# A change to a kernel

A Trainium2 kernel in Tile. Each change is traced through the code before it is run; then its result is given, and at the end why.

## The inputs

From the reference program:

~~~python
D_MODEL = 1024
BATCH = 1
SEQ = 512
DEPTH = 2
N_MEM = 256
HEAD_DIM = 64
MIX_WIDTH = D_MODEL
MEM_HEADS = 4
MEM_WIDTH = MEM_HEADS * HEAD_DIM
MAIN_WIDTH = MIX_WIDTH - MEM_WIDTH
SB_HEADS = MAIN_WIDTH // HEAD_DIM
CONV_WIDTH = 3
D_FF = -(-8 * D_MODEL // (3 * 256)) * 256
N_A_LAYERS = DEPTH // 2
N_B_LAYERS = DEPTH - N_A_LAYERS
BLOCK_Q = 128
EPS = 1e-6
kernel_name = "shortconv_stickbreaking_yoco_hybrid"
_drawn_inputs = setup_inputs
def setup_inputs(seed: int = 0) -> dict:
    key = jax.random.key(seed)
    ks = jax.random.split(key, 16)
    f32 = jnp.float32
    def nrm(k, shape, fan_in):
        return jax.random.normal(k, shape, f32) * (fan_in ** -0.5)
    def gain(k, shape):
        return jnp.ones(shape, f32) + 0.02 * jax.random.normal(k, shape, f32)
    x = jax.random.normal(ks[0], (BATCH, SEQ, D_MODEL), f32)
    mem = jax.random.normal(ks[1], (BATCH, N_MEM, D_MODEL), f32)
    return {
        "x": x,
        "mem": mem,
        "mix_norm": gain(ks[2], (DEPTH, D_MODEL)),
        "a_in": nrm(ks[3], (N_A_LAYERS, D_MODEL, 3 * MAIN_WIDTH + MEM_WIDTH), D_MODEL),
        "conv_w": nrm(ks[4], (N_A_LAYERS, CONV_WIDTH, MAIN_WIDTH), CONV_WIDTH),
        "b_in": nrm(ks[5], (N_B_LAYERS, D_MODEL, MAIN_WIDTH + MEM_WIDTH), D_MODEL),
        "kv_norm": gain(ks[6], (D_MODEL,)),
        "w_kv_shared": nrm(ks[7], (D_MODEL, 2 * MAIN_WIDTH), D_MODEL),
        "w_mem_kv": nrm(ks[8], (DEPTH, D_MODEL, 2 * MEM_WIDTH), D_MODEL),
        "w_o": nrm(ks[9], (DEPTH, MIX_WIDTH, D_MODEL), MIX_WIDTH),
        "ffn_norm": gain(ks[10], (DEPTH, D_MODEL)),
        "w_gate": nrm(ks[11], (DEPTH, D_MODEL, D_FF), D_MODEL),
        "w_up": nrm(ks[12], (DEPTH, D_MODEL, D_FF), D_MODEL),
        "w_down": nrm(ks[13], (DEPTH, D_FF, D_MODEL), D_FF),
        "mem_norm": gain(ks[14], (D_MODEL,)),
        "final_norm": gain(ks[15], (D_MODEL,)),
    }
def setup_inputs(seed=0):
    import zlib
    import numpy as np
    out = dict(_drawn_inputs(seed))
    spreads = {}
    factors = {'kv_norm': 19.279, 'ffn_norm': 3.429, 'mem_norm': 8.0, 'final_norm': 8.218}
    for name, (base, spread) in spreads.items():
        noise = np.random.default_rng([zlib.crc32(name.encode()), seed]).standard_normal(out[name].shape)
        drawn = base * np.exp(spread * noise) if base else spread * noise
        out[name] = __import__('jax').numpy.asarray(drawn.astype(out[name].dtype))
    for name, factor in factors.items():
        out[name] = (out[name] * factor).astype(out[name].dtype)
    return out
~~~

## The kernel

This version passes the check below.

~~~python
import heapq
from contextlib import ExitStack
import concourse.bass as bass
import concourse.tile as tile
from concourse import mybir
from concourse.masks import make_identity
from concourse._compat import with_exitstack
F32 = mybir.dt.float32
F32R = mybir.dt.float32r
BF16 = mybir.dt.bfloat16
AF = mybir.ActivationFunctionType
ALU = mybir.AluOpType
AX = mybir.AxisListType
P = 128
D = 1024
S = 512
NT = S // P
KT = D // P
M = 256
NM = M // P
HD = 64
MAIN = 768
MEMW = 256
PAIRS = MAIN // P
CONV = 3
EPS = 1e-6
SCALE = 0.125
A_B, A_U, A_Q, A_C = 0, MAIN, 2 * MAIN, 2 * MAIN + MEMW
HI, LO = 0, 1
A_BUFS = 25
W_BUFS = 9
RAW_BUFS = 2
T_BUFS = 9
BIG_BUFS = 2
FF_GROUPS = ((0, 4), (4, 8), (8, 11))
SEVEN = FF_GROUPS[:2]
TAIL = 3
WARM = 18
STICK_PACE = 4900
MEM_PACE = 12000, 10000
TURN_PACE = 600
LAG_OUT = 8000
LAG_OUT_LATE = 6000
LAG_DOWN = 8000
LAG_MEM = 6000
LAG_NEXT = 3000
LAG_SECOND = 3000
TURN_AFTER = 2
SUM_AFTER = 5
class Lanes:
    def __init__(self):
        self.now = 0
        self.heap = []
        self.n = 0
        self.live = set()
    def spawn(self, gen, after=0):
        self.n += 1
        self.live.add(gen)
        heapq.heappush(self.heap, (self.now + after, self.n, gen))
        return gen
    def step(self, gen):
        try:
            return next(gen)
        except StopIteration:
            self.live.discard(gen)
            return None
    def pump(self):
        while self.heap and self.heap[0][0] <= self.now:
            due, n, gen = heapq.heappop(self.heap)
            wait = self.step(gen)
            if wait is not None:
                heapq.heappush(self.heap, (max(due + wait, self.now - 2000), n, gen))
    def finish(self, *gens):
        for gen in gens:
            while gen in self.live:
                self.step(gen)
        self.heap = [e for e in self.heap if e[2] in self.live]
        heapq.heapify(self.heap)
    def until(self, gen, ready):
        while not ready():
            assert gen in self.live
            self.step(gen)
@with_exitstack
def trunk(ctx: ExitStack, tc: tile.TileContext, x, x_t, mem, mem_t, by_partition, a_in, b_in,
          w_kv_shared, w_mem_kv, w_o, w_gate, w_up, w_down, final_norm, out):
    nc = tc.nc
    lanes = Lanes()
    const = ctx.enter_context(tc.tile_pool(name="const", bufs=1))
    wpool = ctx.enter_context(tc.tile_pool(name="wpool", bufs=2))
    apool = ctx.enter_context(tc.tile_pool(name="apool", bufs=A_BUFS))
    tpool = ctx.enter_context(tc.tile_pool(name="tpool", bufs=T_BUFS))
    small = ctx.enter_context(tc.tile_pool(name="small", bufs=8))
    ps = ctx.enter_context(tc.tile_pool(name="ps", bufs=4, space=bass.MemoryType.PSUM))
    def slot(shape, dtype, name):
        return apool.tile(shape, dtype, tag="a", name=name)
    def t2(shape, dtype, name):
        return tpool.tile(shape, dtype, tag="t2", name=name)
    def acc(name):
        return ps.tile([P, 512], F32, tag="acc", name=name, bufs=4)
    def att(name):
        return ps.tile([P, 512], F32, tag="att", name=name, bufs=4)
    def mm(dst, a, b, start, stop):
        nc.tensor.matmul(dst, a, b, start=start, stop=stop)
        n = 1
        for d in dst.shape[1:]:
            n *= d
        lanes.now += n
    def transpose(dst, src, idn):
        keep(nc.tensor.transpose(dst, src, idn))
        lanes.now += P
    ordered = [True]
    def keep(ins):
        if ordered[0]:
            tc.keep_in_program_order(ins)
    def hi_of(dst, src):
        keep(nc.scalar.activation(dst, src, AF.Copy))
    def lo_of(dst, src, hi):
        keep(nc.vector.tensor_tensor(dst, src, hi.bitcast(F32), ALU.subtract))
    nw = [0]
    def raw_tile(shape):
        nw[0] += 1
        return wpool.tile(shape, F32, tag="raw", name=f"raw{nw[0]}", bufs=RAW_BUFS)
    def big_tile(shape, dtype, name):
        return wpool.tile(shape, dtype, tag="big", name=name, bufs=BIG_BUFS)
    def split(raw, nk, n):
        nw[0] += 1
        h = wpool.tile([P, nk, n], F32R, tag="w", name=f"wh{nw[0]}", bufs=W_BUFS)
        l = wpool.tile([P, nk, n], F32R, tag="w", name=f"wl{nw[0]}", bufs=W_BUFS)
        hi_of(h, raw)
        lo_of(l, raw, h)
        return h, l
    def load_cols(w, c0, parts=1):
        raw = raw_tile([P, KT, 256])
        n = 256 // parts
        for i in range(parts):
            nc.sync.dma_start(raw[:, :, i * n:(i + 1) * n],
                              w[:, c0 + i * n:c0 + (i + 1) * n].rearrange("(k p) c -> p k c", p=P))
        return raw
    def cols(w, c0, raw=None):
        raw = load_cols(w, c0) if raw is None else raw
        return [lambda h=h: split(raw[:, :, h * P:(h + 1) * P], KT, P) for h in range(2)]
    def rows(w, pieces, c0, n):
        for i in range(0, len(pieces), 2):
            two = pieces[i:i + 2]
            nk = len(two[0])
            raw = raw_tile([P, 2 * nk, n])
            if len(two) == 2 and two[1][0] == two[0][-1] + 1:
                spans = [(0, two[0] + two[1])]
            else:
                spans = [(j * nk, kts) for j, kts in enumerate(two)]
            for at, kts in spans:
                nc.sync.dma_start(raw[:, at:at + len(kts), :],
                                  w[kts[0] * P:(kts[-1] + 1) * P, c0:c0 + n].rearrange("(k p) c -> p k c", p=P))
            for j, kts in enumerate(two):
                yield kts, split(raw[:, j * nk:j * nk + len(kts), :], len(kts), n)
    xt = [const.tile([P, D], F32, name=f"x{t}") for t in range(NT)]
    def load_x(t):
        nc.sync.dma_start(xt[t], x[0, t * P:(t + 1) * P, :])
    ident = const.tile([P, P], F32, name="ident")
    make_identity(nc, ident)
    minus_half = const.tile([P, 1], F32, name="minus_half")
    nc.gpsimd.memset(minus_half, -0.5)
    p_cols = const.tile([P, 66], F32, name="p_cols")
    nc.scalar.dma_start(p_cols, by_partition)
    g_mix = [p_cols[:, 0:8], p_cols[:, 8:16]]
    g_ffn = [p_cols[:, 16:24], p_cols[:, 24:32]]
    g_kv, cw, g_mem = p_cols[:, 32:40], p_cols[:, 40:58], p_cols[:, 58:66]
    first_x = [slot([P, 2, S], F32, f"xt{g}") for g in range(KT // 2)]
    first_w = [raw_tile([P, 4, 512]) for _ in range(2)]
    def first_of(k, n):
        return first_x[k // 2][:, k % 2:k % 2 + n, :], first_w[k // 4][:, k % 4:k % 4 + n, :]
    for k, n, queue in ((0, 1, nc.scalar), (1, 1, nc.scalar), (2, 2, nc.sync), (4, 2, nc.sync), (6, 2, nc.sync)):
        fx, fw = first_of(k, n)
        some = slice(k * P, (k + n) * P)
        nc.sync.dma_start(fx, x_t[some, :].rearrange("(k p) t -> p k t", p=P))
        queue.dma_start(fw, a_in[0, some, A_Q:A_Q + 512].rearrange("(k p) c -> p k c", p=P))
    for t in range(NT):
        load_x(t)
    warm = att("warm")
    for i in range(WARM):
        transpose(warm[:, i % 4 * P:(i % 4 + 1) * P], ident, ident)
    def load_table(func, after):
        nc.scalar.activation(small.tile([P, 1], F32, tag="table", name=f"table_{func}"), after, func)
    def sum_tile(name):
        return small.tile([P, 2], F32, tag="ss", name=f"ss_{name}")
    def square_sum(ss, xrow, hf, name, dve=False):
        row = xrow[:, hf * 512:(hf + 1) * 512]
        junk = tpool.tile([P, 512], BF16, tag="junk", name=f"junk_{name}{hf}", bufs=2)
        if dve:
            keep(nc.vector.scalar_tensor_tensor(junk, row, 1.0 / D, row, ALU.mult, ALU.mult,
                                                accum_out=ss[:, hf:hf + 1]))
        else:
            keep(nc.scalar.activation(junk, row, AF.Square, scale=1.0 / 32.0, accum_out=ss[:, hf:hf + 1]))
    def rstd_of(ss, name, r=None):
        m = small.tile([P, 1], F32, tag="ms", name=f"ms_{name}")
        keep(nc.vector.tensor_scalar(m, ss[:, 0:1], ss[:, 1:2], EPS, ALU.add, ALU.add))
        r = small.tile([P, 1], F32, tag="rstd", name=f"rstd_{name}") if r is None else r
        nc.gpsimd.tensor_tensor(r, m, minus_half, ALU.pow)
        return r
    class Feat:
        def __init__(self, name, width):
            self.per = 1024 // width
            self.name = name
            self.t = [[slot([P, self.per, width], F32R, f"{name}{hl}{g}")
                       for g in range(KT // self.per)] for hl in "hl"]
        def at(self, kt, hl, lo, hi):
            return self.t[hl][kt // self.per][:, kt % self.per, lo:hi]
    class Normed:
        def __init__(self, into, lag, paired=False):
            self.into, self.lag, self.paired = into, lag, paired
            self.name = into[0][0].name
            self.xn = {}
            self.chains = []
        def add(self, t, src, r):
            xn = slot([P, D], F32, f"xn_{self.name}{t}")
            keep(nc.vector.tensor_scalar(xn[:, 0:512], src[:, 0:512], r, None, ALU.mult))
            keep(nc.scalar.activation(xn[:, 512:D], src[:, 512:D], AF.Copy, scale=r))
            self.xn[t] = xn
            if t % 2:
                after = self.lag + (LAG_SECOND if t > 1 else 0)
                self.chains.append([lanes.spawn(g, after + i * LAG_NEXT)
                                    for i, g in enumerate(self.turn(t // 2))])
        def turn(self, tp):
            two = [self.xn.pop(2 * tp + u) for u in range(2)]
            banks = []
            def split(i, g):
                feat, gain = self.into[i]
                parts = []
                for j in range(2):
                    k = 2 * g + j
                    parts.append([feat.at(k, hl, tp * 256, (tp + 1) * 256) for hl in (HI, LO)]
                                 + [banks[g][:, j * 256:(j + 1) * 256], gain[:, k:k + 1]])
                for group in ([parts] if self.paired else [[p] for p in parts]):
                    for h, _, src, gc in group:
                        keep(nc.scalar.activation(h, src, AF.Copy, scale=gc))
                    for h, l, src, gc in group:
                        keep(nc.vector.scalar_tensor_tensor(l, src, gc, h.bitcast(F32), ALU.mult, ALU.subtract))
            def first():
                for g in range(KT // 2):
                    b = att(f"tr_{self.name}{tp}{g}")
                    banks.append(b)
                    for j in range(2):
                        for u in range(2):
                            transpose(b[:, (2 * j + u) * P:(2 * j + u + 1) * P],
                                      two[u][:, (2 * g + j) * P:(2 * g + j + 1) * P], ident)
                    split(0, g)
                    if g < KT // 2 - 1:
                        yield TURN_PACE
            def other(i):
                for g in range(KT // 2):
                    split(i, g)
                    yield TURN_PACE
            return [first()] + [other(i) for i in range(1, len(self.into))]
    def three(dst, a, b, first, last):
        mm(dst, a(HI), b(HI), first, False)
        mm(dst, a(HI), b(LO), False, False)
        mm(dst, a(LO), b(HI), False, last)
    def by_feature(dst, w, feat, lo, hi):
        for k in range(KT):
            three(dst, lambda hl: w[hl][:, k, :], lambda hl: feat.at(k, hl, lo, hi), k == 0, k == KT - 1)
            lanes.pump()
    class Opening:
        def __init__(self, make, first, second):
            self.make = make
            self.first, self.second = first, second
        def prepare(self):
            self.gets = self.first() + self.second()
            self.w = [get() for get in self.gets[:2]]
        def run(self, feat, chains):
            banks = []
            for s0, s1, need in ((0, 256, chains[0]), (256, 512, chains[1])):
                lanes.finish(need[0])
                for i in range(4):
                    if i == len(self.w):
                        self.w.append(self.gets[i]())
                    if i == len(banks):
                        banks.append(self.make(i))
                    by_feature(banks[i][:, s0:s1], self.w[i], feat, s0, s1)
            return banks
    def by_token(w, pieces, c0, n, lhs, ntok, name, done, tail=1):
        banks = [acc(f"{name}{t}") for t in range(ntok)]
        got = []
        nk = sum(len(p) for p in pieces)
        at = 0
        for i, (kts, wp) in enumerate(rows(w, pieces, c0, n)):
            got.append((at, kts, wp))
            at += len(kts)
            if i >= len(pieces) - tail and i != len(pieces) - 1:
                continue
            for t in range(ntok):
                for a, ks, (wh, wl) in got:
                    for j, k in enumerate(ks):
                        three(banks[t][:, :n], lambda hl: lhs(k, hl, t), lambda hl: (wh, wl)[hl][:, j, :],
                              a + j == 0, a + j == nk - 1)
                        lanes.pump()
                if i == len(pieces) - 1:
                    done(t, banks[t])
            got = []
    def normed(t, src, into, name, dve):
        ss = sum_tile(name)
        for hf in range(2):
            square_sum(ss, src, hf, name, dve[hf])
        into.add(t, src, rstd_of(ss, name))
    hmix = Feat("hmix0", S)
    wide = [[None] * (KT // 2) for _ in "hl"]
    def parts_x(k, lo_only=False):
        fx = first_of(k, 1)[0][:, 0, :]
        h, l, g = hmix.at(k, HI, 0, S), hmix.at(k, LO, 0, S), g_mix[0][:, k:k + 1]
        if k == 0 and not lo_only:
            keep(nc.vector.tensor_scalar(h, fx, g, None, ALU.mult))
        elif not lo_only:
            keep(nc.scalar.activation(h, fx, AF.Copy, scale=g))
        return lambda: keep(nc.vector.scalar_tensor_tensor(l, fx, g, h.bitcast(F32), ALU.mult, ALU.subtract))
    def parts_w(k, n):
        g = k // 2
        if k % 2 == 0:
            for hl in (HI, LO):
                wide[hl][g] = wpool.tile([P, 2, 512], F32R, tag="w", name=f"wf{'hl'[hl]}{g}", bufs=W_BUFS)
        h, l = [wide[hl][g][:, k % 2:k % 2 + n, :] for hl in (HI, LO)]
        fw = first_of(k, n)[1]
        hi_of(h, fw)
        lo_of(l, fw, h)
    banks = [acc(f"pa{i}") for i in range(4)]
    def first_mm(i, k, a, b):
        mm(banks[i], wide[a][k // 2][:, k % 2, i * P:(i + 1) * P], hmix.at(k, b, 0, S),
           (k, a, b) == (0, HI, HI), (k, a, b) == (KT - 1, HI, LO))
    for k in range(2):
        low = parts_x(k)
        parts_w(k, 1)
        low()
        for a, b in ((HI, HI), (LO, HI), (HI, LO)):
            for i in range(4):
                first_mm(i, k, a, b)
    for g in range(1, KT // 2):
        low = parts_x(2 * g)
        parts_w(2 * g, 2)
        low()
        parts_x(2 * g + 1)()
        if g == 1:
            for k in (2, 3):
                for a, b in ((HI, HI), (LO, HI), (HI, LO)):
                    for i in range(4):
                        first_mm(i, k, a, b)
    ordered[0] = False
    u_raw = load_cols(a_in[0], A_U)
    memt = [slot([P, D], F32, f"mem{m}") for m in range(NM)]
    for m in range(NM):
        nc.sync.dma_start(memt[m], mem[0, m * P:(m + 1) * P, :])
    mem_x = [slot([P, 4, M], F32, f"memx{g}") for g in range(2)]
    for g in range(2):
        nc.sync.dma_start(mem_x[g], mem_t[g * 512:(g + 1) * 512, :].rearrange("(k p) t -> p k t", p=P))
    rx = const.tile([P, NT], F32, name="rx")
    scales = big_tile([P, 4, S], F32, "scales")
    r_row, r2_row, r_all = (scales[:, i, :] for i in range(3))
    nc.gpsimd.memset(r_all, 1.0)
    ssx = [sum_tile(f"x{t}") for t in range(NT)]
    for t in range(NT):
        for hf in range(2):
            square_sum(ssx[t], xt[t], hf, f"x{t}", hf == 1)
        rstd_of(ssx[t], f"x{t}", rx[:, t:t + 1])
        part = r_all[:, t * P:(t + 1) * P]
        nc.vector.tensor_scalar(part, part, rx[:, t:t + 1], None, ALU.mult)
    for i in range(4):
        for k in range(KT // 2, KT):
            for a, b in ((HI, HI), (LO, HI), (HI, LO)):
                first_mm(i, k, a, b)
    row = att("tr_r")
    for t in range(NT):
        transpose(row[:, t * P:(t + 1) * P], r_all[:, t * P:(t + 1) * P], ident)
    nc.scalar.activation(r_row, row, AF.Copy)
    nc.scalar.activation(r2_row, row, AF.Square)
    memT = Feat("memT", M)
    rm = const.tile([P, NM], F32, name="rm")
    rm_row, rm_all = scales[:, 3, 0:M], scales[:, 3, M:2 * M]
    nc.gpsimd.memset(rm_all, 1.0)
    def memory():
        for m in range(NM):
            ss = sum_tile(f"m{m}")
            for hf in range(2):
                square_sum(ss, memt[m], hf, f"m{m}")
            rstd_of(ss, f"m{m}", rm[:, m:m + 1])
            part = rm_all[:, m * P:(m + 1) * P]
            nc.vector.tensor_scalar(part, part, rm[:, m:m + 1], None, ALU.mult)
            yield TURN_PACE
        for k in range(KT):
            h, l = memT.at(k, HI, 0, M), memT.at(k, LO, 0, M)
            src, g = mem_x[k // 4][:, k % 4, :], g_mem[:, k:k + 1]
            nc.scalar.activation(h, src, AF.Copy, scale=g)
            nc.vector.scalar_tensor_tensor(l, src, g, h.bitcast(F32), ALU.mult, ALU.subtract)
            yield TURN_PACE
        b = att("tr_rm")
        for m in range(NM):
            transpose(b[:, m * P:(m + 1) * P], rm_all[:, m * P:(m + 1) * P], ident)
        nc.scalar.activation(rm_row, b[:, :M], AF.Copy)
    remembered = lanes.spawn(memory(), LAG_MEM)
    def queries(b, name):
        q = slot([P, 2, S], F32R, name)
        for hh in range(2):
            r = hh * HD
            own, other = slice(r, r + HD), slice(HD - r, P - r)
            nc.scalar.activation(q[own, hh, :], b[own, :], AF.Copy, scale=SCALE)
            nc.vector.scalar_tensor_tensor(q[other, hh, :], b[own, :], SCALE, q[own, hh, :].bitcast(F32),
                                           ALU.mult, ALU.subtract)
        return q
    def keys(b, kd, kl):
        for hh in range(2):
            r = hh * HD
            own, other = slice(r, r + HD), slice(HD - r, P - r)
            hi_of(kd[own, hh, :], b[own, :])
            hi_of(kd[other, hh, :], b[own, :])
            lo_of(kl[own, hh, :], b[own, :], kd[own, hh, :])
    def scores_of(dst, q, hh, t, kd, kl):
        mm(dst, q[:, hh, t * P:(t + 1) * P], kd, True, False)
        mm(dst, q[:, hh, t * P:(t + 1) * P], kl, False, True)
    def zero_rows(kl):
        for hh in range(2):
            nc.gpsimd.memset(kl[HD - hh * HD:P - hh * HD, hh, :].bitcast(F32), 0.0)
    def mem_kv(layer):
        mk = []
        mv = slot([P, 2, 4, 2, HD], F32R, f"mv{layer}")
        w = w_mem_kv[layer]
        for c, get in enumerate(cols(w, 0)):
            b = acc(f"mk{layer}{c}")
            by_feature(b[:, :M], get(), memT, 0, M)
            k = slot([P, 4, M], F32R, f"mk{layer}{c}")
            zero_rows(k[:, 2:4, :])
            kf = t2([P, M], F32, f"mkf{layer}{c}")
            nc.vector.tensor_tensor(kf, b[:, :M], rm_row, ALU.mult)
            keys(kf, k[:, 0:2, :], k[:, 2:4, :])
            mk.append(k)
        def done(t, b):
            src = b[:, :MEMW].rearrange("p (h d) -> p h d", h=4)
            h = mv[:, t, :, HI, :]
            nc.scalar.activation(h, src, AF.Copy, scale=rm[:, t:t + 1])
            nc.vector.scalar_tensor_tensor(mv[:, t, :, LO, :], src, rm[:, t:t + 1], h.bitcast(F32),
                                           ALU.mult, ALU.subtract)
        by_token(w, [[0, 1, 2, 3], [4, 5, 6, 7]], MEMW, MEMW,
                 lambda k, hl, t: memT.at(k, hl, t * P, (t + 1) * P), NM, f"mv{layer}", done)
        return mk, mv
    def stacked_pv(pv, r, yf, name):
        tmp = t2([P, S], F32, f"pv_{name}")
        nc.scalar.activation(tmp[r:r + HD, :], pv[HD:P, :], AF.Copy)
        nc.vector.tensor_tensor(yf[r:r + HD, :], pv[0:HD, :], tmp[r:r + HD, :], ALU.add)
    def split_y(yf, name):
        y = slot([P, 2, S], F32R, name)
        hi_of(y[:, HI, :], yf)
        lo_of(y[:, LO, :], yf, y[:, HI, :])
        return y
    def mem_attention(qs, layer, ys, pace):
        mk, mv = mkv[layer]
        prob, pT, yfs = {}, {}, {}
        def scores(head, tp):
            pair, nm = head // 2, f"{layer}{head}{tp}"
            sc = att(f"sc{nm}")
            for u in range(2):
                t = 2 * tp + u
                scores_of(sc[:, u * M:(u + 1) * M], qs[pair], head % 2, t, mk[pair][:, head % 2, :],
                          mk[pair][:, 2 + head % 2, :])
            sc3 = sc.rearrange("p (u m) -> p u m", u=2)
            mx = small.tile([P, 2], F32, tag="mx", name=f"mx{nm}")
            nc.vector.tensor_reduce(mx, sc3, axis=AX.X, op=ALU.max, negate=True)
            if layer == 0:
                nc.vector.tensor_tensor(mx, mx, rx[:, 2 * tp:2 * tp + 2], ALU.mult)
            pr = t2([P, 2, M], F32, f"pr{nm}")
            sm = small.tile([P, 2], F32, tag="sm", name=f"sm{nm}")
            for u in range(2):
                nc.scalar.activation(pr[:, u, :], sc3[:, u, :], AF.Exp, bias=mx[:, u:u + 1],
                                     scale=rx[:, 2 * tp + u:2 * tp + u + 1] if layer == 0 else 1.0,
                                     accum_out=sm[:, u:u + 1])
            rs = small.tile([P, 2], F32, tag="rs", name=f"rs{nm}")
            nc.vector.reciprocal(rs, sm)
            for u in range(2):
                nc.vector.tensor_scalar(pr[:, u, :], pr[:, u, :], rs[:, u:u + 1], None, ALU.mult)
            prob[head, tp] = pr
            if (head, tp) == (3, 1):
                load_table((AF.Silu, AF.Sigmoid)[layer], sm[:, 1:2])
        def turn(head, tp):
            nm = f"{layer}{head}{tp}"
            if tp == 0:
                pT[head] = [slot([P, NM, S], F32R, f"pT{hl}{nm}") for hl in "hl"]
            pr = prob.pop((head, tp))
            b = att(f"pt{nm}")
            b4 = b.rearrange("p (m u c) -> p m u c", m=NM, u=2)
            for m in range(NM):
                for u in range(2):
                    transpose(b4[:, m, u, :], pr[:, u, m * P:(m + 1) * P], ident)
            src = b.rearrange("p (m c) -> p m c", m=NM)
            dst = [p_[:, :, tp * 256:(tp + 1) * 256] for p_ in pT[head]]
            hi_of(dst[HI], src)
            lo_of(dst[LO], src, dst[HI])
        def weighted(head):
            pair, r, nm = head // 2, head % 2 * HD, f"{layer}{head}"
            if r == 0:
                yfs[pair] = t2([P, S], F32, f"ymf{layer}{pair}")
            pt = pT.pop(head)
            pv = att(f"pv{nm}")
            both = mv[:, :, head, :, :].rearrange("p m a d -> p m (a d)")
            mm(pv, both[:, 0, :], pt[HI][:, 0, :], True, False)
            for m in range(NM):
                mm(pv[0:HD, :], mv[:, m, head, HI, :], pt[LO][:, m, :], False, False)
            mm(pv, both[:, 1, :], pt[HI][:, 1, :], False, True)
            stacked_pv(pv, r, yfs[pair], nm)
            if r:
                ys.append(split_y(yfs.pop(pair), f"ym{layer}{pair}"))
        steps = [(head, tp) for head in range(4) for tp in range(2)]
        for n in range(len(steps) + 3):
            if n < len(steps):
                scores(*steps[n])
            if 0 <= n - 1 < len(steps):
                yield pace // 2
                turn(*steps[n - 1])
            if 0 <= n - 2 < len(steps) and steps[n - 2][1]:
                weighted(steps[n - 2][0])
            yield pace // 2
    ymain = [None] * PAIRS
    ym = []
    qma = [queries(banks[c], f"qm_a{c}") for c in range(2)]
    mkv = []
    for cc in range(3):
        cg, cus = [], []
        for c in range(2):
            f = 2 * cc + c
            if cc == 0:
                b = banks[2 + c]
            else:
                b = acc(f"cg{f}")
                if c == 0:
                    gets = cols(a_in[0], A_C + cc * 256)
                by_feature(b, gets[c](), hmix, 0, S)
            t = t2([P, S], F32, f"cgs{f}")
            nc.scalar.activation(t, b, AF.Copy)
            nc.gpsimd.tensor_tensor(t, t, r2_row, ALU.mult)
            cg.append(t)
        for c, get in enumerate(cols(a_in[0], A_U + cc * 256, None if cc else u_raw)):
            f = 2 * cc + c
            b = acc(f"u{f}")
            by_feature(b, get(), hmix, 0, S)
            cu = t2([P, S + CONV - 1], F32, f"cu{f}")
            nc.gpsimd.memset(cu[:, 0:CONV - 1], 0.0)
            nc.vector.tensor_tensor(cu[:, CONV - 1:], b, cg[c], ALU.mult)
            cv = cg[c]
            nc.vector.tensor_scalar(cv, cu[:, 0:S], cw[:, f:f + 1], None, ALU.mult)
            for k in range(1, CONV):
                nc.vector.scalar_tensor_tensor(cv, cu[:, k:k + S], cw[:, 6 * k + f:6 * k + f + 1], cv,
                                               ALU.mult, ALU.add)
            nc.gpsimd.tensor_tensor(cv, cv, r_row, ALU.mult)
        for c, get in enumerate(cols(a_in[0], A_B + cc * 256)):
            f = 2 * cc + c
            b = acc(f"bg{f}")
            by_feature(b, get(), hmix, 0, S)
            nc.vector.tensor_tensor(cg[c], b, cg[c], ALU.mult)
            ymain[f] = split_y(cg[c], f"ya{f}")
        if cc == 0:
            lanes.finish(remembered)
            mkv.append(mem_kv(0))
            mat = lanes.spawn(mem_attention(qma, 0, ym, MEM_PACE[0]))
        if cc == 1:
            mkv.append(mem_kv(1))
    lanes.finish(mat)
    def residual(t, hf, b, ss, name):
        part = xt[t][:, hf * 512:(hf + 1) * 512]
        nc.vector.tensor_tensor(part, b, part, ALU.add)
        if ss is not None:
            square_sum(ss[t], xt[t], hf, f"{name}{t}")
    def sums(name):
        return [sum_tile(f"{name}{t}") for t in range(NT)]
    def ylhs(ys):
        return lambda k, hl, t: ys(k)[:, hl, t * P:(t + 1) * P]
    def out_proj(layer, ys, then):
        ss = sums(f"sso{layer}")
        for hf in range(2):
            def done(t, b):
                residual(t, hf, b, ss, f"o{layer}")
                if hf == 1:
                    then(t, rstd_of(ss[t], f"o{layer}{t}"))
            by_token(w_o[layer], [[6, 7], [0, 1], [2, 3], [4, 5]], hf * 512, 512, ylhs(ys), NT,
                     f"o{layer}{hf}", done, tail=TAIL if hf else 1)
    def out_proj_late(layer, ys, last, opening, then):
        for hf in range(2):
            by_token(w_o[layer], [[6, 7], [0, 1], [2, 3]], hf * 512, 512, ylhs(ys), NT,
                     f"o{layer}{hf}", lambda t, b: residual(t, hf, b, None, f"oa{layer}"))
        wp = [list(rows(w_o[layer], [[4, 5]], hf * 512, 512))[0][1] for hf in range(2)]
        last()
        opening.prepare()
        ss = sums(f"sso{layer}")
        for t in range(NT):
            for hf in range(2):
                b = acc(f"ol{layer}{t}{hf}")
                for j, k in enumerate((4, 5)):
                    three(b, lambda hl: ylhs(ys)(k, hl, t), lambda hl: wp[hf][hl][:, j, :], j == 0, j == 1)
                    lanes.pump()
                residual(t, hf, b, ss, f"ob{layer}")
            then(t, rstd_of(ss[t], f"o{layer}{t}"))
    def ffn_opening(layer):
        held = {}
        def first():
            held["g"], held["u"] = cols(w_gate[layer], 0), cols(w_up[layer], 0)
            return [held["g"][0], held["u"][0]]
        return Opening(lambda i: att(f"gu{layer}{i}"), first, lambda: [held["g"][1], held["u"][1]])
    def seven_lhs(even, odd, name):
        h0, h1 = slice(0, 256), slice(256, 512)
        sub = lambda dst, a, b: nc.vector.tensor_tensor(dst, a, b, ALU.subtract)
        diff = t2([P, S], F32, f"ns_{name}")
        n4 = t2([P, 256], F32, f"n4_{name}")
        sub(diff[:, h0], even[:, h1], odd[:, h1])
        sub(diff[:, h1], even[:, h0], even[:, h1])
        sub(even[:, h1], even[:, h0], diff[:, h0])
        sub(n4, odd[:, h0], even[:, h1])
        o, e, d = (split_y(v, f"{name}{n}") for v, n in ((odd, "o"), (even, "e"), (diff, "d")))
        n = slot([P, 2, 256], F32R, f"{name}n")
        hi_of(n[:, HI, :], n4)
        lo_of(n[:, LO, :], n4, n[:, HI, :])
        home = {"A11": (e, 0), "A12": (o, 0), "A22": (o, 1), "N1": (d, 0), "S3": (d, 1), "S2": (e, 1),
                "N4": (n, 0)}
        def at(operand, hl, t):
            y, hf = home[operand]
            return y[:, hl, hf * 256 + t * P:hf * 256 + (t + 1) * P]
        return at
    def seven_products(w, g0, lhs, name):
        n = len(lhs)
        rows4 = w[2 * g0 * P:2 * (g0 + n) * P, :].rearrange("(c two p) n -> p c two n", two=2, p=P)
        def block(i, j):
            return rows4[:, :, i, j * 512:(j + 1) * 512]
        def load(raw, first, second=None):
            tc.keep_in_program_order(nc.sync.dma_start(raw, block(*first)))
            if second is not None:
                tc.keep_in_program_order(nc.gpsimd.dma_start(raw, block(*second), accum_op=ALU.add))
            return raw
        def product(make, operand, raw):
            banks = [make(f"{operand}_{name}{t}") for t in range(2)]
            for c in range(0, n, 2):
                wp = split(raw[:, c:c + 2, :], 2, 512)
                for j in range(2):
                    for t in range(2):
                        three(banks[t], lambda hl: lhs[c + j](operand, hl, t), lambda hl: wp[hl][:, j, :],
                              c + j == 0, c + j == n - 1)
                        lanes.pump()
            return banks
        def copies(banks):
            held = [t2([P, S], F32, f"v_{name}{t}") for t in range(2)]
            for t in range(2):
                nc.scalar.activation(held[t], banks[t], AF.Copy)
            return held
        def plus(dst, raw):
            for c in range(0, n, 2):
                nc.vector.tensor_tensor(dst[:, c:c + 2, :], dst[:, c:c + 2, :], raw[:, c:c + 2, :], ALU.add)
        def onto(t, hf, v, op=ALU.add):
            part = xt[t][:, hf * 512:(hf + 1) * 512]
            nc.vector.tensor_tensor(part, part, v, op)
        shape = [P, n, 512]
        r1 = load(big_tile(shape, F32, f"b11_{name}"), (0, 0))
        r2 = load(big_tile(shape, F32, f"t1_{name}"), (0, 0), (0, 1))
        r3 = load(raw_tile(shape), (0, 1), (1, 1))
        v = copies(product(acc, "A11", r1))
        for t in range(2):
            onto(t, 0, v[t])
        u = copies(product(acc, "N1", r2))
        b3 = product(att, "S3", r3)
        plus(r1, r3)
        b2 = product(att, "S2", r1)
        w = [t2([P, S], F32, f"w_{name}{t}") for t in range(2)]
        for t in range(2):
            nc.vector.tensor_tensor(v[t], b2[t], v[t], ALU.subtract)
            nc.vector.tensor_tensor(w[t], b3[t], v[t], ALU.subtract)
        r4 = load(big_tile(shape, F32, f"b21_{name}"), (1, 0))
        b = product(acc, "A12", r4)
        for t in range(2):
            onto(t, 0, b[t])
        r5 = load(raw_tile(shape), (1, 1))
        plus(r1, r4)
        b = product(acc, "N4", r5)
        for t in range(2):
            onto(t, 1, b[t])
        b = product(att, "A22", r1)
        for t in range(2):
            onto(2 + t, 0, b[t])
        left = []
        for t in range(2):
            left += [lambda t=t: onto(t, 1, v[t])]
        for t in range(2):
            left += [lambda t=t: onto(t, 1, u[t]), lambda t=t: onto(2 + t, 1, u[t])]
        for t in range(2):
            left += [lambda t=t: onto(2 + t, 0, w[t]), lambda t=t: onto(2 + t, 1, w[t], ALU.subtract)]
        return left
    def ffn(layer, h, chains, opening, then, half=lambda t, hf: None):
        ss = sums(f"ssf{layer}")
        pending = []
        for g0, g1 in FF_GROUPS:
            hid = {}
            seven = (g0, g1) in SEVEN
            for c in range(g0, g1):
                if c == 0:
                    banks = opening.run(h, chains)
                else:
                    gg = cols(w_gate[layer], c * 256)
                    uu = cols(w_up[layer], c * 256)
                for i in range(2):
                    f = 2 * c + i
                    if c == 0:
                        bg, bu = banks[2 * i:2 * i + 2]
                    else:
                        bg, bu = att(f"g{layer}{f}"), att(f"u{layer}{f}")
                        wg, wu = gg[i](), uu[i]()
                        by_feature(bg, wg, h, 0, S)
                        by_feature(bu, wu, h, 0, S)
                    sg = t2([P, S], F32, f"sg{layer}{f}")
                    nc.scalar.activation(sg, bg, AF.Silu)
                    nc.vector.tensor_tensor(sg, sg, bu, ALU.mult)
                    for add in pending[:3]:
                        add()
                    del pending[:3]
                    if not seven:
                        hid[f] = split_y(sg, f"hid{layer}{f}")
                    elif i == 0:
                        even = sg
                    else:
                        hid[c] = seven_lhs(even, sg, f"hid{layer}{c}")
            if seven:
                pending += seven_products(w_down[layer], g0, [hid[c] for c in range(g0, g1)], f"d{layer}{g0}")
                continue
            last = g1 == 11
            for hf in range(2):
                def done(t, b):
                    residual(t, hf, b, ss if last else None, f"f{layer}{g0}")
                    if last:
                        half(t, hf)
                    if last and hf == 1:
                        then(t, rstd_of(ss[t], f"f{layer}{t}"))
                by_token(w_down[layer], [[2 * c, 2 * c + 1] for c in range(g0, g1)], hf * 512, 512,
                         ylhs(lambda k: hid[k]), NT, f"d{layer}{g0}{hf}", done, tail=TAIL if last and hf else 1)
    def ys(k):
        return ymain[k] if k < PAIRS else ym[k - PAIRS]
    h = Feat("hffn0", S)
    nh = Normed([(h, g_ffn[0])], LAG_OUT)
    opening = ffn_opening(0)
    def to_ffn(t, r):
        nh.add(t, xt[t], r)
        if t == 1:
            opening.prepare()
    out_proj(0, ys, to_ffn)
    hq = Feat("hmix1", S)
    hkv = Feat("hkv", S)
    nq = Normed([(hq, g_mix[1]), (hkv, g_kv)], LAG_DOWN)
    def both_norms(t, r):
        nq.add(t, xt[t], r)
        if t == 1:
            first.prepare()
    first = Opening(lambda i: acc(f"pb{i}"), lambda: cols(b_in[0], MAIN), lambda: cols(b_in[0], 0))
    ffn(0, h, nh.chains, opening, both_norms)
    key_lo = []
    for i in range(BIG_BUFS):
        two = big_tile([P, 2, 2, S], F32R, f"kl{i}")
        key_lo += [two[:, j] for j in range(2)]
    for kl in key_lo:
        zero_rows(kl)
    qs = [None] * PAIRS
    ks = [None] * PAIRS
    vs = {}
    ymain = [None] * PAIRS
    ym = []
    def values(g4):
        def done(t, b):
            if t % 2 == 0:
                vs[g4, t // 2] = slot([P, 2, 4, 2, HD], F32R, f"v{g4}{t}")
            dst = vs[g4, t // 2][:, t % 2]
            src = b[:, :256].rearrange("p (h d) -> p h d", d=HD)
            hi_of(dst[:, :, HI, :], src)
            lo_of(dst[:, :, LO, :], src, dst[:, :, HI, :])
        by_token(w_kv_shared, [[0, 1, 2, 3], [4, 5, 6, 7]], MAIN + g4 * 256, 256,
                 lambda k, hl, t: hkv.at(k, hl, t * P, (t + 1) * P), NT, f"v{g4}", done)
    def value(t, head, both):
        v = vs[head // 4, t // 2][:, t % 2, head % 4]
        return v.rearrange("p a d -> p (a d)") if both else v[:, HI, :]
    def causal(block, fill):
        nc.gpsimd.affine_select(out=block, in_=block, pattern=[[-1, P]], compare_op=ALU.is_gt,
                                fill=fill, base=0, channel_multiplier=1)
    def stick(pace):
        weight, aT, pvs, yfs = {}, {}, {}, {}
        def weigh(p, hh, i):
            q, (kd, kl) = qs[p], ks[p]
            n, nm = (i + 1) * P, f"{p}{hh}{i}"
            z = att(f"z{nm}")[:, :n]
            scores_of(z, q, hh, i, kd[:, hh, :n], kl[:, hh, :n])
            sn = t2([P, S], F32, f"sn{nm}")
            sp = t2([P, S], F32, f"sp{nm}")
            nc.scalar.activation(sn[:, :n], z, AF.Sigmoid, scale=-1.0)
            causal(sn[:, i * P:n], 1.0)
            nc.scalar.activation(sp[:, :n], z, AF.Sigmoid)
            causal(sp[:, i * P:n], 0.0)
            back = sn[:, 1:n][:, ::-1]
            nc.vector.tensor_tensor_scan(back, back, back, 1.0, ALU.mult, ALU.bypass)
            nc.vector.tensor_tensor(sp[:, :n - 1], sp[:, :n - 1], sn[:, 1:n], ALU.mult)
            weight[p, hh, i] = sp
            if (p, hh, i) == (PAIRS - 1, 1, NT - 1):
                load_table(AF.Silu, sp[:, n - 1:n])
        def turn(p, hh, i):
            n, u, nm = (i + 1) * P, i % 2, f"{p}{hh}{i}"
            if u == 0:
                aT[p, hh, i // 2] = [slot([P, 4, 256], F32R, f"aT{hl}{nm}") for hl in "hl"]
            sp = weight.pop((p, hh, i))
            b = att(f"at{nm}")
            for j in range(i + 1):
                transpose(b[:, j * P:(j + 1) * P], sp[:, j * P:(j + 1) * P], ident)
            src = b[:, :n].rearrange("p (j c) -> p j c", j=i + 1)
            dst = [a[:, 0:i + 1, u * P:(u + 1) * P] for a in aT[p, hh, i // 2]]
            hi_of(dst[HI], src)
            lo_of(dst[LO], src, dst[HI])
        def weighted(p, hh, ip):
            head, r = 2 * p + hh, hh * HD
            if ip == 0:
                pvs[head] = att(f"av{head}")
                if hh == 0:
                    yfs[p] = t2([P, S], F32, f"ysf{p}")
            pv, a = pvs[head], aT.pop((p, hh, ip))
            top = 2 * ip + 1
            for part, j in [(HI, 0)] + [(LO, j) for j in range(top + 1)] + [(HI, j) for j in range(1, top + 1)]:
                s0 = P if j == top else 0
                mm(pv[0:P if part == HI else HD, ip * 256 + s0:(ip + 1) * 256], value(j, head, part == HI),
                   a[part][:, j, s0:256], part == HI and j == 0, part == HI and j == top)
            if ip == 1:
                stacked_pv(pvs.pop(head), r, yfs[p], f"s{head}")
                if hh == 1:
                    ymain[p] = split_y(yfs.pop(p), f"ys{p}")
        steps = [(p, hh, i) for p in range(PAIRS) for hh in range(2) for i in range(NT)]
        N = len(steps)
        for n in range(N + SUM_AFTER):
            if n < N:
                while ks[steps[n][0]] is None:
                    yield 1000
                weigh(*steps[n])
            if 0 <= n - TURN_AFTER < N:
                turn(*steps[n - TURN_AFTER])
            if 0 <= n - SUM_AFTER < N and steps[n - SUM_AFTER][2] % 2:
                p, hh, i = steps[n - SUM_AFTER]
                weighted(p, hh, i // 2)
            yield int(pace * (steps[min(n, N - 1)][2] + 1) / 2.5)
    banks = first.run(hq, nq.chains)
    for chain in nq.chains:
        lanes.finish(*chain)
    mat = lanes.spawn(mem_attention([queries(banks[c], f"qm_b{c}") for c in range(2)], 1, ym, MEM_PACE[1]))
    for p in range(2):
        qs[p] = queries(banks[2 + p], f"q{p}")
    for c2 in range(1, 3):
        for c, get in enumerate(cols(b_in[0], c2 * 256)):
            b = acc(f"q{c2}{c}")
            by_feature(b, get(), hq, 0, S)
            qs[2 * c2 + c] = queries(b, f"q{2 * c2 + c}")
    for c2 in range(3):
        values(c2)
        if c2 == 0:
            lanes.finish(mat)
        for c, get in enumerate(cols(w_kv_shared, c2 * 256)):
            b = acc(f"k{c2}{c}")
            by_feature(b, get(), hkv, 0, S)
            p = 2 * c2 + c
            kd = slot([P, 2, S], F32R, f"kd{p}")
            kl = key_lo[p % len(key_lo)]
            keys(b, kd, kl)
            ks[p] = kd, kl
            if p == 1:
                sticks = lanes.spawn(stick(STICK_PACE))
    def ys_late(k):
        if k < PAIRS:
            lanes.until(sticks, lambda: ymain[k] is not None)
        return ys(k)
    h = Feat("hffn1", S)
    nh = Normed([(h, g_ffn[1])], LAG_OUT_LATE)
    opening = ffn_opening(1)
    out_proj_late(1, ys_late, lambda: lanes.finish(sticks), opening,
                  lambda t, r: nh.add(t, xt[t], r))
    g_final = slot([P, D], F32, "g_final")
    nc.sync.dma_start(g_final, final_norm.partition_broadcast(P))
    xg = {}
    def gained(t, hf):
        if hf == 0:
            xg[t] = slot([P, D], F32, f"out{t}")
        c = slice(hf * 512, (hf + 1) * 512)
        nc.vector.tensor_tensor(xg[t][:, c], xt[t][:, c], g_final[:, c], ALU.mult)
    def finish(t, r):
        o = xg[t]
        nc.vector.tensor_scalar(o[:, 512:D], o[:, 512:D], r, None, ALU.mult)
        nc.scalar.activation(o[:, 0:512], o[:, 0:512], AF.Copy, scale=r)
        for c in (slice(512, D), slice(0, 512)):
            nc.sync.dma_start(out[0, t * P:(t + 1) * P, c], o[:, c])
    ffn(1, h, nh.chains, opening, finish, gained)
def laid_out(inputs):
    import numpy as np
    a = inputs["a_in"]
    b, c, u, q = (a[:, :, i * MAIN:(i + 1) * MAIN] for i in range(4))
    tiles = [inputs["mix_norm"], inputs["ffn_norm"], inputs["kv_norm"], inputs["conv_w"], inputs["mem_norm"]]
    return {
        "x": inputs["x"], "x_t": inputs["x"][0].T, "mem": inputs["mem"],
        "mem_t": inputs["mem"][0].T,
        "by_partition": np.concatenate([t.reshape(-1, P) for t in tiles]).T,
        "a_in": np.concatenate([b, u, q, c], axis=2), "b_in": inputs["b_in"],
        "w_kv_shared": inputs["w_kv_shared"], "w_mem_kv": inputs["w_mem_kv"], "w_o": inputs["w_o"],
        "w_gate": inputs["w_gate"], "w_up": inputs["w_up"], "w_down": inputs["w_down"],
        "final_norm": inputs["final_norm"],
    }
def kernel(**inputs):
    import numpy as _np
    import concourse.bacc as _bacc
    import concourse.tile as _tile
    from concourse import mybir as _mybir
    from concourse.bass_utils import run_bass_kernel_spmd as _run
    nc = _bacc.Bacc("TRN2", target_bir_lowering=False, num_devices=1)
    arrays, args = {}, []
    for name, a in laid_out({k: _np.asarray(v) for k, v in inputs.items()}).items():
        a = _np.ascontiguousarray(a)
        arrays[f"in_{name}_dram"] = a
        args.append(nc.dram_tensor(f"in_{name}_dram", a.shape, _mybir.dt.from_np(a.dtype),
                                   kind="ExternalInput").ap())
    args.append(nc.dram_tensor("out_0_dram", (1, S, D), F32, kind="ExternalOutput").ap())
    with _tile.TileContext(nc) as tc:
        trunk(tc, *args)
    r = _run(nc, [arrays], core_ids=[0])
    return r.results[0]["out_0_dram"]
~~~

## The check

Each version is built for the chip and then run in the instruction-level simulator with its race detector on. The run must end, and the outputs must be finite and agree with the reference within bounds. A version can fail by a data race, a semaphore race, a deadlock, NaN or inf, wrong values, a read of memory that it has not written, or a refusal by the build. The simulator fills memory that was never written with NaN and refuses most reads of bytes that still belong to an earlier tile. Tile gives a tile its slot at its first write; tiles of one tag take their slots in the order in which the code first writes them, while other ready work may be reordered; a deadlock over slots is found when the kernel is built.

## Change 1, to the kernel above

~~~diff
--- before.py
+++ after.py
@@ -341,7 +341,6 @@
                 for a, b in ((HI, HI), (LO, HI), (HI, LO)):
                     for i in range(4):
                         first_mm(i, k, a, b)
-    ordered[0] = False
     u_raw = load_cols(a_in[0], A_U)
     memt = [slot([P, D], F32, f"mem{m}") for m in range(NM)]
     for m in range(NM):
@@ -353,35 +352,59 @@
     scales = big_tile([P, 4, S], F32, "scales")
     r_row, r2_row, r_all = (scales[:, i, :] for i in range(3))
     nc.gpsimd.memset(r_all, 1.0)
+    def ones_times(part, r):
+        keep(nc.vector.tensor_scalar(part, part, r, None, ALU.mult))
     ssx = [sum_tile(f"x{t}") for t in range(NT)]
     for t in range(NT):
         for hf in range(2):
             square_sum(ssx[t], xt[t], hf, f"x{t}", hf == 1)
         rstd_of(ssx[t], f"x{t}", rx[:, t:t + 1])
-        part = r_all[:, t * P:(t + 1) * P]
-        nc.vector.tensor_scalar(part, part, rx[:, t:t + 1], None, ALU.mult)
+    for t in range(NT):
+        ones_times(r_all[:, t * P:(t + 1) * P], rx[:, t:t + 1])
+    def queries(b, name):
+        q = slot([P, 2, S], F32R, name)
+        for hh in range(2):
+            r = hh * HD
+            own, other = slice(r, r + HD), slice(HD - r, P - r)
+            keep(nc.scalar.activation(q[own, hh, :], b[own, :], AF.Copy, scale=SCALE))
+            keep(nc.vector.scalar_tensor_tensor(q[other, hh, :], b[own, :], SCALE, q[own, hh, :].bitcast(F32),
+                                                ALU.mult, ALU.subtract))
+        return q
+    def gate(b, f):
+        t = t2([P, S], F32, f"cgs{f}")
+        keep(nc.scalar.activation(t, b, AF.Copy))
+        nc.gpsimd.tensor_tensor(t, t, r2_row, ALU.mult)
+        return t
+    qma, first_cg = [], []
+    u_gets = cols(a_in[0], A_U, u_raw)
+    row = att("tr_r")
     for i in range(4):
         for k in range(KT // 2, KT):
             for a, b in ((HI, HI), (LO, HI), (HI, LO)):
                 first_mm(i, k, a, b)
-    row = att("tr_r")
-    for t in range(NT):
-        transpose(row[:, t * P:(t + 1) * P], r_all[:, t * P:(t + 1) * P], ident)
-    nc.scalar.activation(r_row, row, AF.Copy)
-    nc.scalar.activation(r2_row, row, AF.Square)
+        if i < 2:
+            qma.append(queries(banks[i], f"qm_a{i}"))
+            continue
+        if i == 2:
+            u_first = u_gets[0]()
+        else:
+            for t in range(NT):
+                transpose(row[:, t * P:(t + 1) * P], r_all[:, t * P:(t + 1) * P], ident)
+            keep(nc.scalar.activation(r_row, row, AF.Copy))
+            keep(nc.scalar.activation(r2_row, row, AF.Square))
+        first_cg.append(gate(banks[i], i - 2))
     memT = Feat("memT", M)
     rm = const.tile([P, NM], F32, name="rm")
     rm_row, rm_all = scales[:, 3, 0:M], scales[:, 3, M:2 * M]
     nc.gpsimd.memset(rm_all, 1.0)
+    for m in range(NM):
+        ss = sum_tile(f"m{m}")
+        for hf in range(2):
+            square_sum(ss, memt[m], hf, f"m{m}")
+        rstd_of(ss, f"m{m}", rm[:, m:m + 1])
+        ones_times(rm_all[:, m * P:(m + 1) * P], rm[:, m:m + 1])
+    ordered[0] = False
     def memory():
-        for m in range(NM):
-            ss = sum_tile(f"m{m}")
-            for hf in range(2):
-                square_sum(ss, memt[m], hf, f"m{m}")
-            rstd_of(ss, f"m{m}", rm[:, m:m + 1])
-            part = rm_all[:, m * P:(m + 1) * P]
-            nc.vector.tensor_scalar(part, part, rm[:, m:m + 1], None, ALU.mult)
-            yield TURN_PACE
         for k in range(KT):
             h, l = memT.at(k, HI, 0, M), memT.at(k, LO, 0, M)
             src, g = mem_x[k // 4][:, k % 4, :], g_mem[:, k:k + 1]
@@ -393,15 +416,6 @@
             transpose(b[:, m * P:(m + 1) * P], rm_all[:, m * P:(m + 1) * P], ident)
         nc.scalar.activation(rm_row, b[:, :M], AF.Copy)
     remembered = lanes.spawn(memory(), LAG_MEM)
-    def queries(b, name):
-        q = slot([P, 2, S], F32R, name)
-        for hh in range(2):
-            r = hh * HD
-            own, other = slice(r, r + HD), slice(HD - r, P - r)
-            nc.scalar.activation(q[own, hh, :], b[own, :], AF.Copy, scale=SCALE)
-            nc.vector.scalar_tensor_tensor(q[other, hh, :], b[own, :], SCALE, q[own, hh, :].bitcast(F32),
-                                           ALU.mult, ALU.subtract)
-        return q
     def keys(b, kd, kl):
         for hh in range(2):
             r = hh * HD
@@ -514,24 +528,20 @@
             yield pace // 2
     ymain = [None] * PAIRS
     ym = []
-    qma = [queries(banks[c], f"qm_a{c}") for c in range(2)]
     mkv = []
     for cc in range(3):
         cg, cus = [], []
         for c in range(2):
             f = 2 * cc + c
             if cc == 0:
-                b = banks[2 + c]
-            else:
-                b = acc(f"cg{f}")
-                if c == 0:
-                    gets = cols(a_in[0], A_C + cc * 256)
-                by_feature(b, gets[c](), hmix, 0, S)
-            t = t2([P, S], F32, f"cgs{f}")
-            nc.scalar.activation(t, b, AF.Copy)
-            nc.gpsimd.tensor_tensor(t, t, r2_row, ALU.mult)
-            cg.append(t)
-        for c, get in enumerate(cols(a_in[0], A_U + cc * 256, None if cc else u_raw)):
+                cg.append(first_cg[c])
+                continue
+            b = acc(f"cg{f}")
+            if c == 0:
+                gets = cols(a_in[0], A_C + cc * 256)
+            by_feature(b, gets[c](), hmix, 0, S)
+            cg.append(gate(b, f))
+        for c, get in enumerate(cols(a_in[0], A_U + cc * 256) if cc else [lambda: u_first, u_gets[1]]):
             f = 2 * cc + c
             b = acc(f"u{f}")
             by_feature(b, get(), hmix, 0, S)
~~~

### Trace

1. The hunks, in order.
 - Hunk 1 drops `ordered[0] = False` after the first matmul groups, so later `keep` calls stay ordered.
 - Hunk 2a: the helper `ones_times` puts the `r_all` products under `keep`, in a second loop over `t`. It touches `scales[:, 2, :]` and `rx`.
 - Hunk 2b: `queries` moves up with `keep`. New `gate(b, f)` writes a "t2" tile and multiplies it by `r2_row`. `u_gets` is made from `u_raw`.
 - Hunk 2c: the loop over `i` now drains each bank after its matmuls: `queries` for i = 0 and 1, `u_first` plus `gate` for i = 2, transposes plus `r_row`/`r2_row` plus `gate` for i = 3.
 - Hunk 2d: the memory square sums leave `memory()` and run before `ordered[0] = False`. They touch tags "ss", "ms", "junk", and `rm`, `rm_all`.
 - Hunk 3 deletes the old `queries`.
 - Hunk 4 deletes the old `qma`, takes `first_cg[c]` when cc == 0, and passes `[lambda: u_first, u_gets[1]]`.

2. Tag "w" has 9 slots. `wide` takes 2 × 4 = 8 tiles of 2·512·4 = 4096 bytes. `u_first` is a `split` giving two tiles of 8·128·4 = 4096 bytes, first written before the i = 3 matmuls. Does it wait on tiles that those matmuls still read? Groups 0 and 1 (k = 0..3) have all their matmuls before this loop: k = 0, 1 in `for k in range(2)`, and k = 2, 3 under `if g == 1`. Four slots are therefore released, and with the ninth slot five are available for two tiles. Closed by `for k in range(KT // 2, KT)`, which reads only groups 2 and 3.

3. Tag "raw" has 2 slots. `first_w` uses both and `u_raw` is third. Its DMA waits for the readers of `first_w[0]`, which are `hi_of(h, fw)` and `lo_of(l, fw, h)` for k = 0..3, all earlier and independent of `u_raw`. As far as this tag goes, `u_first` waits only for that DMA. No cycle.

4. Tag "a" has 25 slots. First writes in order: `first_x` 4, `hmix` 8, `memt` 2, `mem_x` 2, now `qma` 2, then `memT` 4. That totals 22, so nothing waits even with none released.

5. PSUM: `banks` fill the four "acc" buffers. "att" holds `warm` and then `tr_r`. Moving `row = att("tr_r")` above the loop does not bind a slot before the first transpose. A transpose writes `row` after all four groups of `mm`, in a bank of its own, so it clears no open group's bits. Closed.

6. Hunk 2a: `ones_times` waits for the GpSimd `pow` that fills `rx[:, t:t+1]`, and that needs only `m` and `minus_half`. Both are produced by instructions ahead of it. Each vector statement's inputs come from earlier statements, so the kept order adds no backward edge. "ss" gets 4 + 2 = 6 tiles out of 8, and "ms" the same.

7. Moved `queries`, i = 0: the producer of `banks[0]` is complete after its k = 7 matmul with flag `(KT - 1, HI, LO)`. The scalar engine writes `q[own]` as F32R and the vector engine then writes `q[other]`, reading one PSUM operand `b[own]` plus one SBUF operand. That satisfies the limit of one PSUM tensor input that the Trainium skill's PSUM page gives. The name `queries` is defined before its use in this loop and later for `qm_b`. Closed.

8. `gate` multiplies on GpSimd: `nc.gpsimd.tensor_tensor(t, t, r2_row, ALU.mult)`. All operands are SBUF, so the engine may read them. Who writes `r2_row` before the first read? `r2_row` is `scales[:, 1, :]`. The writes to `scales` up to the loop are `nc.gpsimd.memset(r_all, 1.0)` and `ones_times(r_all[...])`, both on index 2 only. The sole writer of index 1 is `keep(nc.scalar.activation(r2_row, row, AF.Square))`.

9. Run the loop by hand.
 - i = 0 and i = 1: matmuls, `queries`, `continue`.
 - i = 2: matmuls, `if i == 2: u_first = u_gets[0]()`, then `first_cg.append(gate(banks[i], i - 2))`, that is `gate(banks[2], 0)`. This emits the copy into `cgs0` and the GpSimd product with `r2_row`.
 - i = 3: matmuls, the `else` branch with four transposes, `r_row`, and `r2_row` for the first time, then `gate(banks[3], 1)`.

 The read at i = 2 precedes the first write of `r2_row` by one whole trip.

10. Could the scheduler place the read after the write? Dependencies come from traced accesses in code order. At i = 2 there is no earlier write of those bytes, so no read-after-write edge exists. The later `AF.Square` write becomes a write-after-read against the gate product and must wait for it. The read therefore comes first on every schedule.

11. What do the bytes hold? `scales` is the first tile of tag "big", so its slot has no earlier tile. `scales` as a whole has a slot, taken by the memset of `r_all`, but index 1, 512 fp32 values per partition, is never written before this read. The simulator holds NaN there. `cgs0` would become NaN, then `cu0` scaled by it, `ymain[0]`, and the output.

12. The second gate, at i = 3, reads `r2_row` after it is written. `r_row` is read only by `nc.gpsimd.tensor_tensor(cv, cv, r_row, ALU.mult)` inside the cc loop, after its write. Those accesses are sound.

13. Hunk 2d: `rm_all` is set by `nc.gpsimd.memset(rm_all, 1.0)` before `ones_times`, and `memt` is filled by its DMAs first. `memory()` then reads `rm_all` for its transposes, after those writes. `rm` is written by `rstd_of` before `mem_kv` uses it. Closed.

14. Hunk 4: for cc == 0, `cg` takes the two `first_cg` tiles, and `get()` returns `u_first` and then splits the second half of `u_raw`. `u_raw` stays live until that second split. Its slot is released afterwards, and no earlier-coded tile needs it. `cols` for `A_C` is now called only when cc > 0 and c == 0, so `gets` exists for c == 1.

15. Weighing: slots, banks and kept order close. One fault is certain on every schedule: `gate(banks[2], 0)` reads `r2_row` before any instruction has written it. The forecast is a read of never-written memory; the NaN it would bring, which could be what is reported instead, is a consequence of that same read.

Verdict before the run: it reads memory that it has not written, or goes out of bounds (chance of passing: 3 in 100).

### Result

The version read memory that it had not written, or went out of bounds.

~~~text
RuntimeError: Attempt to read data for sbuf tensor scales_230 (id: 41) accessed memory that's uninitialized
~~~

## Trying a fix

Steps 8 to 11 found it: `scales_230` in the message is the tile `scales`, whose index 1, `r2_row`, `gate(banks[2], 0)` reads before the `else:` branch writes it. A repair can fill `r2_row` ahead of that gate, keeping both early drains; deleting `else:` does so.

~~~diff
--- before.py
+++ after.py
@@ -388,5 +388,4 @@
         if i == 2:
             u_first = u_gets[0]()
-        else:
             for t in range(NT):
                 transpose(row[:, t * P:(t + 1) * P], r_all[:, t * P:(t + 1) * P], ident)
~~~

At i = 2 the four transposes, `r_row` and `r2_row` now precede the gate; at i = 3 only the second gate follows. `row` is written once, in its own "att" bank, while bank 3 may be accumulating in another, so no group's bits are cleared. The transposes need only `r_all` and `ident`, both produced by earlier code. Slot counts for "w", "raw", "t2" and "a" are unchanged. The remaining risk is a fault that the early stop hid in the moved memory sums or the wider kept order. Chance of passing: 91 in 100.

The patched version passed the check.

The run confirms that filling `r2_row` ahead of the first gate suffices, and that the early stop hid no other fault; the patched version was not run on a chip. It cures the fault. The kept copy that drains `banks[2]` now follows `r_row` and `r2_row`, which wait for the transposes. Another place to mend is the product alone, moved below the loop. No hunk was tested by itself.

## Why change 1 failed

The deciding rule is that a dependency follows code order: Tile traces a read with no earlier write of its bytes as depending on none, and a write coded later waits for that read. Before the change, `r2_row` was written ahead of the `cc` loop that multiplied by it.

A chip would be harmed (not run): it would multiply `cgs0` by whatever lies in SBUF, and the code carries that into `ymain[0]`.

The trace in hindsight. The forecast was right. Step 9 decided it, with step 8, which had shown that only index 2 of `scales` was written before the loop. Recounted: eight `wide` tiles and two from `u_first` against 9 "w" slots, with four released; 4 + 8 + 2 + 2 + 2 + 4 = 22 of 25 "a" slots; 6 of 8 for "ss" and "ms".

The result settles the doubt left in step 15, that a NaN could be reported instead: the uninitialized read itself was reported. The patched version's pass agrees with steps 2 to 7, 13 and 14 as far as the lines they share. Its transposes now come before the last twelve `mm` of the fourth group in the code (k = 4 to 7), while that group is open, so for step 5 it is the separate bank that counts, and not that order.

To carry over. When a step is moved up in the code, as here into a loop whose trips differ by branch, check (for each trip, if it is in a loop) that every operand it reads has been written by code that comes earlier, slice by slice where one tile holds several named rows.
